# A change to a kernel

A Trainium2 kernel in Tile for eight cores. Each change is traced through the code before it is run; then its result is given, and at the end why.

## The inputs

From the reference program:

~~~python
D_MODEL = 1024
BATCH = 1
SEQ = 2048
DEPTH = 1
N_ATTN_HEADS = 4
ATTN_HEAD_DIM = 64
ATTN_V_DIM = 2 * ATTN_HEAD_DIM
ATTN_WIDTH = N_ATTN_HEADS * ATTN_V_DIM
LRU_WIDTH = D_MODEL - ATTN_WIDTH
LRU_BLOCKS = 8
LRU_BLOCK_DIM = LRU_WIDTH // LRU_BLOCKS
LRU_CONV_WIDTH = 4
LRU_CONV_LEFT = 2
LRU_C = 8.0
N_DIRECTIONS = 2
IN_WIDTH = 3 * ATTN_WIDTH + 2 * LRU_WIDTH
D_FF = 2816
FFN_CONV_WIDTH = 3
FFN_CONV_LEFT = (FFN_CONV_WIDTH - 1) // 2
Q_BLOCK = 128
NORM_EPS = 1e-6
kernel_name = "hymba_diffattn_rglru_convglu_encoder"
_drawn_inputs = setup_float32
def setup_float32(seed: int = 0) -> dict:
    key = jax.random.key(0)
    ks = jax.random.split(key, 24)
    f32 = jnp.float32
    def nrm(k, shape, scale):
        return jax.random.normal(k, shape, f32) * scale
    a0 = jax.random.uniform(ks[12], (DEPTH, N_DIRECTIONS, LRU_WIDTH), f32, 0.9, 0.999)
    s0 = a0 ** (1.0 / LRU_C)
    lru_lambda = jnp.log(s0) - jnp.log1p(-s0)
    return {
        "x": jax.random.normal(ks[0], (BATCH, SEQ, D_MODEL), f32),
        "attn_norm_g": 1.0 + nrm(ks[1], (DEPTH, D_MODEL), 0.02),
        "w_in": nrm(ks[2], (DEPTH, D_MODEL, IN_WIDTH), D_MODEL ** -0.5),
        "lambda_q1": nrm(ks[3], (DEPTH, ATTN_HEAD_DIM), 0.1),
        "lambda_k1": nrm(ks[4], (DEPTH, ATTN_HEAD_DIM), 0.1),
        "lambda_q2": nrm(ks[5], (DEPTH, ATTN_HEAD_DIM), 0.1),
        "lambda_k2": nrm(ks[6], (DEPTH, ATTN_HEAD_DIM), 0.1),
        "subln_g": 1.0 + nrm(ks[7], (DEPTH, ATTN_V_DIM), 0.02),
        "lru_conv_w": nrm(ks[8], (DEPTH, LRU_CONV_WIDTH, LRU_WIDTH), LRU_CONV_WIDTH ** -0.5),
        "lru_conv_b": nrm(ks[9], (DEPTH, LRU_WIDTH), 0.02),
        "lru_w_a": nrm(ks[10], (DEPTH, N_DIRECTIONS, LRU_BLOCKS, LRU_BLOCK_DIM, LRU_BLOCK_DIM), LRU_BLOCK_DIM ** -0.5),
        "lru_b_a": nrm(ks[11], (DEPTH, N_DIRECTIONS, LRU_WIDTH), 0.1),
        "lru_w_x": nrm(ks[13], (DEPTH, N_DIRECTIONS, LRU_BLOCKS, LRU_BLOCK_DIM, LRU_BLOCK_DIM), LRU_BLOCK_DIM ** -0.5),
        "lru_b_x": nrm(ks[14], (DEPTH, N_DIRECTIONS, LRU_WIDTH), 0.1),
        "lru_lambda": lru_lambda,
        "w_out": nrm(ks[15], (DEPTH, D_MODEL, D_MODEL), D_MODEL ** -0.5),
        "ffn_norm_g": 1.0 + nrm(ks[16], (DEPTH, D_MODEL), 0.02),
        "w_up": nrm(ks[17], (DEPTH, D_MODEL, 2 * D_FF), D_MODEL ** -0.5),
        "ffn_conv_w": nrm(ks[18], (DEPTH, FFN_CONV_WIDTH, 2 * D_FF), FFN_CONV_WIDTH ** -0.5),
        "ffn_conv_b": nrm(ks[19], (DEPTH, 2 * D_FF), 0.02),
        "w_down": nrm(ks[20], (DEPTH, D_FF, D_MODEL), D_FF ** -0.5),
        "final_norm_g": 1.0 + nrm(ks[21], (D_MODEL,), 0.02),
    }
def setup_float32(seed=0):
    import zlib
    import numpy as np
    out = dict(_drawn_inputs(seed))
    spreads = {}
    factors = {'lambda_q1': 3.932,
     'lambda_k1': 2.854,
     'lambda_q2': 8.0,
     'subln_g': 5.196,
     'lru_b_a': 5.804,
     'lru_b_x': 4.545,
     'ffn_norm_g': 4.282,
     'ffn_conv_b': 4.373,
     'final_norm_g': 2.746}
    for name, (base, spread) in spreads.items():
        noise = np.random.default_rng([zlib.crc32(name.encode()), seed]).standard_normal(out[name].shape)
        drawn = base * np.exp(spread * noise) if base else spread * noise
        out[name] = __import__('jax').numpy.asarray(drawn.astype(out[name].dtype))
    for name, factor in factors.items():
        out[name] = (out[name] * factor).astype(out[name].dtype)
    return out
def setup_inputs():
    return {k: jnp.asarray(v).astype(jnp.bfloat16) for k, v in setup_float32(0).items()}
~~~

## The kernel

This version passes the check below.

~~~python
import numpy as np
import ml_dtypes
import concourse.bass as bass
import concourse.tile as tile
from concourse import mybir
BF = mybir.dt.bfloat16
F32 = mybir.dt.float32
AF = mybir.ActivationFunctionType
ALU = mybir.AluOpType
AX = mybir.AxisListType
GROUPS = [list(range(8))]
EPS = 1e-6
D = 1024
S = 2048
DFF = 2816
KB = 1024
def input_shard_spec():
    ch = ("core_a", "core_b", "hbm")
    return {
        "lru_conv_w": (None, None, ch),
        "lru_conv_b": (None, ch),
        "lru_w_a": (None, None, ch, None, None),
        "lru_b_a": (None, None, ch),
        "lru_w_x": (None, None, ch, None, None),
        "lru_b_x": (None, None, ch),
        "lru_lambda": (None, None, ch),
    }
def _tables():
    bf = ml_dtypes.bfloat16
    t = np.arange(S)
    hi, lo = (t // 128) * 128.0, (t % 128) * 1.0
    one, zero = np.ones(S), np.zeros(S)
    aug = np.zeros((8, 3, 5, S), np.float32)
    corr = np.zeros((8, 128, 128), np.float32)
    sc = np.zeros((8, 4), np.float32)
    j = np.arange(128)[:, None]
    i = np.arange(128)[None, :]
    for r in range(8):
        c = 8.0 * 2.0 ** (-2 * (r // 2 + 1))
        aug[r, 0] = np.stack([-c * hi, -c * lo, one, one, zero])
        aug[r, 1] = -aug[r, 0]
        aug[r, 1, 2:4] = -1.0
        aug[r, 2] = np.stack([one, one, c * hi, c * lo, one])
        corr[r] = -2.0 * c * np.maximum(j - i, 0)
        sc[r] = [1.0 - r % 2, -(r % 2), 0.0 if r == 0 else 1.0, 0.0 if r == 7 else 1.0]
    return aug.astype(bf), corr.astype(bf), sc
def kernel(tc, ins, outs):
    nc = tc.nc
    with tc.tile_pool(name="sb", bufs=1) as sb, tc.tile_pool(
        name="ps", bufs=1, space=bass.MemoryType.PSUM
    ) as ps:
        ET = mybir.EngineType
        with tc.manual_schedule(engines={ET.PE, ET.Activation, ET.DVE, ET.Pool, ET.SP}):
            _body(tc, nc, ins, outs, sb, ps)
def _body(tc, nc, ins, outs, sb, ps):
    pe, act, dve, pool, sp = nc.tensor, nc.scalar, nc.vector, nc.gpsimd, nc.sync
    cnt = [0]
    def T(shape, dt, off, name):
        cnt[0] += 1
        n = f"{name}_{cnt[0]}"
        return sb.tile(shape, dt, offset=off, name=n, tag=n)
    def P(shape, bank, name, dt=F32):
        cnt[0] += 1
        n = f"{name}_{cnt[0]}"
        return ps.tile(shape, dt, offset=bank * 2048, name=n, tag=n)
    cur = [0]
    def C(shape, dt, name):
        size = int(np.prod(shape[1:])) * (2 if dt == BF else 4)
        size = (size + 31) // 32 * 32
        t = T(shape, dt, cur[0], name)
        cur[0] += size
        return t
    pid = nc.partition_id()
    aug_np, corr_np, sc_np = _tables()
    id_d = nc.inline_tensor(np.eye(128).astype(ml_dtypes.bfloat16), name="id_tab")
    aug_d = nc.inline_tensor(aug_np, name="aug_tab")
    sc_d = nc.inline_tensor(sc_np, name="sc_tab")
    ct_d = nc.inline_tensor(corr_np, name="corr_tab")
    halo_d = nc.dram_tensor("halo_rows", [8, 2, D], BF)
    ident_t = C([128, 128], BF, "ident")
    corr_t = C([128, 128], BF, "corr")
    ident, corr = ident_t[:], corr_t[:]
    ident2t = C([128, 64], BF, "ident2t")
    eps = C([128, 2], F32, "eps")
    sct = C([128, 4], F32, "sct")
    gatt = C([128, 8], BF, "gatt")
    gatt32 = C([128, 8], F32, "gatt32")
    gffn = C([128, 8], BF, "gffn")
    gffn32 = C([128, 8], F32, "gffn32")
    gsub = C([128, 1], BF, "gsub")
    gsub32 = C([128, 1], F32, "gsub32")
    gfin = C([128, D], BF, "gfin")
    cwr = C([44, 4, 128], BF, "cwr")
    cw32 = C([128, 4, 44], F32, "cw32")
    lpar = C([128, 8], BF, "lpar")
    lpar32 = C([128, 8], F32, "lpar32")
    kk = C([128, 6], F32, "kk")
    wga = C([64, 2, 64], BF, "wga")
    wgx = C([64, 2, 64], BF, "wgx")
    dg = C([64, 4, 128], BF, "dg")
    lq = C([128, 4, 64], BF, "lq")
    lp = C([128, 2, 64], F32, "lp")
    ls = C([128, 4], F32, "ls")
    fac = C([128, 1], F32, "fac")
    ssq = C([128, 4], F32, "ssq")
    mhalf = C([128, 4], F32, "mhalf")
    rs = C([128, 16], F32, "rs")
    rso = C([128, 8], F32, "rso")
    fss = C([128, 8], F32, "fss")
    hcol = C([128, 8, 2], BF, "hcol")
    O_WOUT = 9 * KB
    assert cur[0] <= O_WOUT, cur[0]
    O_WUP = O_WOUT + 16 * KB
    O_WDN = O_WUP + 88 * KB
    O_R = O_WDN + 44 * KB
    cur[0] = O_R
    rQ = C([69, 8, 512], BF, "rQ")
    QR = C([69, 8, 256], BF, "QR")
    V = C([128, 16, 129], BF, "V")
    O_PT = cur[0]
    cur[0] += 6 * KB
    oS = [C([128, 8, 128], BF, "oS") for _ in range(2)]
    cS = [C([128, 8, 128], BF, "cS") for _ in range(2)]
    yr = C([128, 4, 256], BF, "yr")
    O_YSD = cur[0]
    ysd = C([64, 8, 256], BF, "ysd")
    xm = C([128, 2, D], BF, "xm")
    O_X2 = cur[0]
    x2 = C([128, 2, D], F32, "x2")
    O_TMP = cur[0]
    rX = T([64, 8, 512], BF, O_X2, "rX")
    win = T([128, 8, 2560], BF, O_WUP, "win")
    o = O_WUP + 44 * KB
    hT = T([128, 8, 256], BF, o, "hT")
    xs = T([128, 2, D], BF, o + 4 * KB, "xs")
    junk = T([128, 2, D], BF, o + 8 * KB, "junk")
    sV = T([128, 8, 2, 129], BF, o + 12 * KB, "sV")
    o = O_WUP + 66 * KB
    sX = T([64, 8, 512], BF, o, "sX")
    sQ = T([64, 8, 512], BF, o + 8 * KB, "sQ")
    x = ins["x"]
    w_in = ins["w_in"]
    for d in range(2):
        hs = slice(64 * d, 64 * d + 64)
        act.dma_start(out=lpar[hs, 7:8], in_=ins["lru_lambda"][:, d, :].rearrange("o c -> c o"))
    sp.dma_start(out=ident, in_=id_d[:, :])
    for t in range(2):
        sp.dma_start(out=xm[:, t, :], in_=x[0, bass.ds(pid * 256 + t * 128, 128), :])
    sp.dma_start(out=gatt[:], in_=ins["attn_norm_g"][0, :].rearrange("(k p) -> p k", p=128))
    def load_win(c0, n):
        sp.dma_start(
            out=win[:, :, c0 : c0 + n], in_=w_in[0, :, c0 : c0 + n].rearrange("(k p) c -> p k c", p=128)
        )
    for c0 in (1536, 2048, 1792, 2304):
        load_win(c0, 256)
    for d in range(2):
        hs = slice(64 * d, 64 * d + 64)
        sp.dma_start(out=lpar[hs, 0:4], in_=ins["lru_conv_w"][0].rearrange("t c -> c t"))
        sp.dma_start(out=lpar[hs, 4:5], in_=ins["lru_conv_b"].rearrange("o c -> c o"))
        sp.dma_start(out=lpar[hs, 5:6], in_=ins["lru_b_a"][:, d, :].rearrange("o c -> c o"))
        sp.dma_start(out=lpar[hs, 6:7], in_=ins["lru_b_x"][:, d, :].rearrange("o c -> c o"))
    sp.dma_start(out=wga[:], in_=ins["lru_w_a"][0, :, 0].rearrange("d i j -> i d j"))
    sp.dma_start(out=wgx[:], in_=ins["lru_w_x"][0, :, 0].rearrange("d i j -> i d j"))
    for i, nm in enumerate(("lambda_q1", "lambda_k1", "lambda_q2", "lambda_k2")):
        sp.dma_start(out=lq[:, i, :], in_=ins[nm][:, :].to_broadcast([128, 64]))
    for c0 in (0, 512, 256, 768):
        load_win(c0, 256)
    load_win(1024, 256)
    load_win(1280, 256)
    pool.dma_start(out=corr, in_=ct_d[bass.ds(pid, 1), :, :].rearrange("o p f -> p (o f)"))
    pool.dma_start(out=sct[:], in_=sc_d[bass.ds(pid, 1), :].to_broadcast([128, 4]))
    warm = T([128, 512], BF, O_PT, "warm")
    dve.memset(warm[:], 0.0)
    dve.memset(eps[:, 0:1], EPS)
    dve.memset(mhalf[:], -0.5)
    dve.memset(sV[:, :, :, 128:129], 1.0)
    xr = T([64, S + 3], BF, O_WDN, "xr")
    dve.memset(xr[:, 0:2], 0.0)
    dve.memset(xr[:, S + 2 : S + 3], 0.0)
    pw = P([128, 512], 7, "pwarm")
    for i in range(14):
        pe.matmul(pw[:], warm[:, 0:128], warm[:], start=True, stop=True)
    dve.tensor_copy(kk[:, 0:1], lpar[:, 7:8])
    act.activation(kk[:, 1:2], kk[:, 0:1], AF.Abs)
    act.activation(kk[:, 1:2], kk[:, 1:2], AF.Exp, scale=-1.0)
    act.activation(kk[:, 1:2], kk[:, 1:2], AF.Ln, bias=1.0)
    def rstd(ap, n, width):
        pool.tensor_scalar(ap, ap, 1.0 / n, EPS, ALU.mult, ALU.add)
        pool.tensor_tensor(ap, ap, mhalf[:, 0:width], ALU.pow)
    act.activation(junk[:, 0, :], xm[:, 0, :], AF.Square, accum_out=ssq[:, 0:1])
    dve.tensor_tensor_reduce(
        junk[:, 1, :], xm[:, 1, :], xm[:, 1, :], 1.0, 0.0, ALU.mult, ALU.add, ssq[:, 1:2]
    )
    dve.tensor_copy(gatt32[:], gatt[:])
    rstd(ssq[:, 0:1], D, 1)
    rstd(ssq[:, 1:2], D, 1)
    for t_, i in ((rQ[64:69, :, 0:256], 0), (QR[64:69, :, :], 1), (rQ[64:69, :, 256:512], 2)):
        pool.dma_start(
            out=t_, in_=aug_d[bass.ds(pid, 1), i, :, :].rearrange("o r (R t) -> (o r) R t", R=8)
        )
    for t in range(2):
        dve.tensor_scalar(xs[:, t, :], xm[:, t, :], ssq[:, t : t + 1], None, ALU.mult)
    for t in range(2):
        tp = P([128, 8, 128], t, "tp", BF)
        for k in range(8):
            pe.transpose(tp[:, k, :], xs[:, t, k * 128 : (k + 1) * 128], ident)
        for k in range(8):
            dst, g = hT[:, k, t * 128 : (t + 1) * 128], gatt32[:, k : k + 1]
            if k % 2:
                act.activation(dst, tp[:, k, :], AF.Copy, scale=g)
            else:
                dve.tensor_scalar(dst, tp[:, k, :], g, None, ALU.mult)
    dve.tensor_scalar(kk[:, 2:3], kk[:, 0:1], -1.0, 0.0, ALU.mult, ALU.max)
    dve.tensor_tensor(kk[:, 3:4], kk[:, 1:2], kk[:, 2:3], ALU.add)
    dve.tensor_scalar(kk[:, 4:5], kk[:, 3:4], -4.0, None, ALU.mult)
    dve.tensor_scalar(kk[:, 5:6], kk[:, 3:4], 4.0, None, ALU.mult)
    kneg, kpos = kk[:, 4:5], kk[:, 5:6]
    nbk = [0]
    def proj(c0, name):
        nbk[0] += 1
        pg = P([128, 256], 4 + nbk[0] % 4, name)
        for k in range(8):
            pe.matmul(pg[:], win[:, k, c0 : c0 + 128], hT[:, k, :], start=k == 0, stop=k == 7)
        return pg
    def proj_qk(m):
        pg = proj(128 * m, "pq")
        for e in range(2):
            dve.tensor_copy(sQ[:, 2 * m + e, 0:256], pg[64 * e : 64 * e + 64, :])
        pg = proj(512 + 128 * m, "pk")
        for e in range(2):
            act.copy(sQ[:, 2 * m + e, 256:512], pg[64 * e : 64 * e + 64, :])
    def proj_v(t):
        nbk[0] += 1
        pv = P([128, 4, 128], 4 + nbk[0] % 4, "pv")
        for k in range(8):
            pe.matmul(
                pv[:], hT[:, k, t * 128 : (t + 1) * 128], win[:, k, 1024:1536], start=k == 0, stop=k == 7
            )
        for c in range(2):
            (act.copy if c else dve.tensor_copy)(sV[:, c::2, t, 0:128], pv[:])
    def alltoall(dst, src, pattern="R p S c -> S p R c", **kw):
        with tc.collective(replica_groups=GROUPS, shared_outs=[dst], sems=1) as cc:
            (recv,) = cc.sems
            cc.remote_dma_broadcast_einops(dst, src, remote_sem=recv, rearrange=pattern, **kw)
            cc.wait_inc(recv, 16, acquire=[dst])
    xcb = T([128, S], BF, O_WDN + 5 * KB, "xcb")
    th_r = T([128, S], F32, O_WDN + 9 * KB, "th_r")
    th_i = T([128, S], BF, O_WDN + 17 * KB, "th_i")
    aa = T([128, S], F32, O_WDN + 21 * KB, "aa")
    tau = T([128, S], BF, O_WDN + 29 * KB, "tau")
    uu = T([128, S], BF, O_WDN + 33 * KB, "uu")
    hh = T([128, S], BF, O_WDN + 9 * KB, "hh")
    def conv(c):
        px = P([128, 512], c % 2, "px")
        for t in range(4):
            pe.matmul(px[:], dg[:, t, :], xr[:, c * 512 + t : c * 512 + t + 512], start=t == 0, stop=t == 3)
        dve.tensor_scalar(xcb[:, c * 512 : c * 512 + 512], px[:], lpar32[:, 4:5], None, ALU.add)
    def gates(c):
        cs = slice(c * 512, (c + 1) * 512)
        for w, i, dst in ((wga, 5, th_r), (wgx, 6, th_i)):
            pr = P([128, 512], i - 3, "pr")
            pe.matmul(pr[:], w[:].rearrange("i d j -> i (d j)"), xcb[0:64, cs], start=True, stop=True)
            act.activation(dst[:, cs], pr[:], AF.Tanh, bias=lpar32[:, i : i + 1], scale=0.5)
        act.activation(aa[:, cs], th_r[:, cs], AF.Exp, bias=kneg, scale=kneg)
        act.activation(tau[:, cs], th_r[:, cs], AF.Tanh, bias=kpos, scale=kpos)
        dve.scalar_tensor_tensor(th_i[:, cs], th_i[:, cs], 1.0, xcb[:, cs], ALU.add, ALU.mult)
        dve.scalar_tensor_tensor(uu[:, cs], aa[:, cs], 0.25, aa[:, cs], ALU.mult, ALU.mult)
        dve.scalar_tensor_tensor(tau[:, cs], uu[:, cs], 0.25, tau[:, cs], ALU.add, ALU.mult)
    for m in range(4):
        pg = proj(1536 + 128 * m, "pxr")
        for e in range(2):
            dve.tensor_copy(sX[:, 2 * m + e, 0:256], pg[64 * e : 64 * e + 64, :])
        pg = proj(2048 + 128 * m, "pgr")
        for e in range(2):
            act.activation(sX[:, 2 * m + e, 256:512], pg[64 * e : 64 * e + 64, :], AF.Gelu_apprx_tanh)
        if m == 2:
            dve.tensor_copy(lpar32[:], lpar[:])
            dve.tensor_scalar(lpar32[:, 5:7], lpar32[:, 5:7], 0.5, None, ALU.mult)
            for h in range(2):
                hs = slice(64 * h, 64 * h + 64)
                dve.tensor_copy(ident2t[hs, :], ident[hs, hs])
                for t in range(4):
                    dve.tensor_scalar(
                        dg[:, t, hs], ident[0:64, 0:64], lpar32[0:64, t : t + 1], None, ALU.mult
                    )
    alltoall(rX[:], sX[:])
    proj_qk(0)
    proj_qk(1)
    dve.tensor_tensor(lp[:], lq[:, 0:4:2, :], lq[:, 1:4:2, :], ALU.mult)
    dve.tensor_reduce(ls[:, 0:2], lp[:], AX.X, ALU.add)
    dve.tensor_copy(xr[:, 2 : S + 2].rearrange("p (R t) -> p R t", R=8), rX[:, :, 0:256])
    proj_qk(2)
    conv(0)
    proj_qk(3)
    conv(1)
    alltoall(rQ[0:64], sQ[:])
    gates(0)
    proj_v(0)
    conv(2)
    gates(1)
    proj_v(1)
    Vr = V[:].rearrange("p (R t) v -> p R (t v)", R=8)
    alltoall(Vr, sV[:].rearrange("p S t v -> p S (t v)"))
    conv(3)
    act.activation(ls[:, 2:4], ls[:, 0:2], AF.Exp)
    dve.tensor_copy(QR[0:64, :, :], rQ[0:64, :, 0:256])
    gates(2)
    gates(3)
    dve.tensor_tensor(ls[:, 0:1], ls[:, 2:3], ls[:, 3:4], ALU.subtract)
    dve.tensor_scalar(ls[:, 1:2], ls[:, 0:1], 0.2, None, ALU.add)
    dve.scalar_tensor_tensor(fac[:], ls[:, 1:2], sct[:, 1:2], sct[:, 0:1], ALU.mult, ALU.add)
    wout = T([128, 8, D], BF, O_WOUT, "wout")
    w_out = ins["w_out"]
    for f in range(4):
        sp.dma_start(out=wout[:, f, :], in_=w_out[0, 128 * f : 128 * f + 128, :])
    for r in range(8):
        sp.dma_start(
            out=wout[16 * r : 16 * r + 16, 4:8, :],
            in_=w_out[0, 512 + 64 * r : 576 + 64 * r, :].rearrange("(f p) n -> p f n", p=16),
        )
    sp.dma_start(out=gffn[:], in_=ins["ffn_norm_g"][0, :].rearrange("(k p) -> p k", p=128))
    sp.dma_start(out=gsub[:], in_=ins["subln_g"].rearrange("o p -> p o"))
    for t in range(3):
        sp.dma_start(out=cwr[:, t, :], in_=ins["ffn_conv_w"][0, t, :].rearrange("(k p) -> k p", p=128))
    sp.dma_start(out=cwr[:, 3, :], in_=ins["ffn_conv_b"][0, :].rearrange("(k p) -> k p", p=128))
    sp.dma_start(out=gfin[:], in_=ins["final_norm_g"].rearrange("(o n) -> o n", o=1).to_broadcast([128, D]))
    wup = []
    for q in range(4):
        w = T([128, 2, 2 * DFF], BF, O_WUP + 22 * KB * q, "wup")
        for k in range(2):
            r0 = (2 * q + k) * 128
            for h in range(2):
                sp.dma_start(
                    out=w[:, k, h * DFF : (h + 1) * DFF],
                    in_=ins["w_up"][0, r0 : r0 + 128, h * DFF : (h + 1) * DFF],
                )
        wup.append(w)
    wdn = [T([128, 11, D], BF, O_WDN + 22 * KB * q, "wdn") for q in range(2)]
    def load_wdn(q):
        for f in range(11):
            r0 = (11 * q + f) * 128
            sp.dma_start(out=wdn[q][:, f, :], in_=ins["w_down"][0, r0 : r0 + 128, :])
    steps = [(par, hf, jp) for par in range(2) for hf in range(2) for jp in range(8)]
    pts, pos = {}, {}
    def scores(g):
        par, hf, jp = steps[g]
        blocks = [par + 2 * (4 * hf + b) for b in range(4)]
        ts = slice(par * 128, par * 128 + 128)
        qv = [rQ[:, 4 * hf : 4 * hf + 4, ts], QR[:, 4 * hf : 4 * hf + 4, ts]]
        s = P([128, 2, 512], 4 * (1 - g % 2), "s")
        for jj in range(2):
            j = 2 * jp + jj
            kt = rQ[:, jp, 256 + jj * 128 : 384 + jj * 128]
            nr = sum(1 for b in blocks if b < j)
            dia = j in blocks
            if nr:
                pe.matmul(
                    s[:, jj, 0 : nr * 128], kt, qv[1][:, 0:nr, :], start=True, stop=True, skip_group_check=True
                )
            if nr < 4:
                pe.matmul(
                    s[:, jj, nr * 128 : 512], kt, qv[0][:, nr:4, :], start=True, stop=not dia,
                    skip_group_check=True,
                )
            if dia:
                pe.matmul(
                    s[:, jj, nr * 128 : nr * 128 + 128], ident, corr, start=False, stop=True,
                    skip_group_check=True,
                )
        pt = T([128, 2, 512], BF, O_PT + 2 * KB * (g % 3), "pt")
        act.activation(pt[:], s[:], AF.Exp, scale=0.125)
        pts[g] = pt
    def pv(g):
        par, hf, jp = steps[g]
        if jp == 0:
            pos[g // 8] = [P([128, 2, 129], 6 + b, "po") for b in range(2)]
        po = pos[g // 8]
        for jj in range(2):
            j = 2 * jp + jj
            for b in range(4):
                pe.matmul(
                    po[b // 2][:, b % 2, :], pts[g][:, jj, b * 128 : (b + 1) * 128], V[:, j, :],
                    start=j == 0 and b % 2 == 0, stop=j == 15, skip_group_check=True,
                )
        if jp == 7:
            g0 = (g // 8) * 4
            for b in range(2):
                r2 = rs[:, g0 + 2 * b : g0 + 2 * b + 2]
                dve.reciprocal(r2, po[b][:, :, 128:129])
                dve.tensor_scalar(r2, r2, fac[:, 0:1], None, ALU.mult)
                for e in range(2):
                    c = 2 * b + e
                    dve.tensor_scalar(
                        oS[par][:, 4 * hf + c, :], po[b][:, e, 0:128], rs[:, g0 + c : g0 + c + 1], None, ALU.mult
                    )
    def attn(g0, g1, fill):
        for g in range(g0, g1):
            if g + 1 < 32:
                scores(g + 1)
            pv(g)
            for fn in fill.get(g, ()):
                fn()
    def lru_sqrt():
        for c in range(4):
            cs = slice(c * 512, (c + 1) * 512)
            act.activation(tau[:, cs], tau[:, cs], AF.Sqrt)
            dve.tensor_tensor(uu[:, cs], tau[:, cs], th_i[:, cs], ALU.mult)
        dve.tensor_tensor_scan(hh[0:64, :], aa[0:64, :], uu[0:64, :], 0.0, ALU.mult, ALU.add)
        dve.tensor_tensor_scan(
            hh[64:128, ::-1], aa[64:128, ::-1], uu[64:128, ::-1], 0.0, ALU.mult, ALU.add
        )
    def lru_out(c):
        py = P([64, 2, 256], 2 + c % 2, "py")
        pe.matmul(py[:], ident2t[:], hh[:, c * 512 : (c + 1) * 512], start=True, stop=True)
        dve.tensor_tensor(
            ysd[:, 2 * c : 2 * c + 2, :], py[:], rX[:, 2 * c : 2 * c + 2, 256:512], ALU.mult
        )
    def lru_send():
        alltoall(yr[:], ysd[:], "R (f p) S c -> S (R p) f c", sizes=dict(f=4))
    hf1 = T([128, 8, 128], BF, O_TMP, "hf1")
    hf2 = T([128, 8, 134], BF, O_YSD, "hf2")
    class Mix:
        def __init__(self, t):
            ob = O_WDN + 22 * KB + 7 * KB * t
            self.t = t
            self.od = T([128, 4, 128], BF, ob, "od")
            self.osq = T([128, 4, 128], BF, ob + KB, "osq")
            self.onT = T([128, 4, 128], BF, ob + 2 * KB, "onT")
            self.hs = T([128, D], BF, ob + 3 * KB, "hs")
            self.xq = T([128, D], BF, ob + 5 * KB, "xq")
        def a(self):
            t, od = self.t, self.od
            dve.tensor_tensor(od[:], cS[t][:, 0:8:2, :], cS[t][:, 1:8:2, :], ALU.add)
            self.ro = rso[:, 4 * t : 4 * t + 4]
            for h in range(4):
                if t == 0:
                    dve.tensor_tensor_reduce(
                        self.osq[:, h, :], od[:, h, :], od[:, h, :], 1.0, 0.0, ALU.mult, ALU.add,
                        self.ro[:, h : h + 1],
                    )
                else:
                    act.activation(self.osq[:, h, :], od[:, h, :], AF.Square, accum_out=self.ro[:, h : h + 1])
            rstd(self.ro, 128, 4)
        def b(self):
            od = self.od
            for h in range(4):
                dve.tensor_scalar(od[:, h, :], od[:, h, :], self.ro[:, h : h + 1], None, ALU.mult)
            tq = P([128, 4, 128], 2, "tq", BF)
            for h in range(4):
                pe.transpose(tq[:, h, :], od[:, h, :], ident)
            if self.t == 0:
                dve.tensor_scalar(self.onT[:], tq[:], gsub32[:, 0:1], None, ALU.mult)
            else:
                act.activation(self.onT[:], tq[:], AF.Copy, scale=gsub32[:, 0:1])
        def c(self, i):
            t = self.t
            if i == 0:
                self.px2 = P([128, 2, 512], 2, "px2")
            ts = slice(t * 128, (t + 1) * 128)
            h = i // 2
            for f in range(4 * (i % 2), 4 * (i % 2) + 4):
                lhs = yr[:, f, ts] if f < 4 else self.onT[:, f - 4, :]
                pe.matmul(
                    self.px2[:, h, :], lhs, wout[:, (f + 4) % 8, h * 512 : (h + 1) * 512], start=f == 0, stop=f == 7
                )
            if i % 2:
                hsl = slice(h * 512, (h + 1) * 512)
                dve.tensor_tensor(x2[:, t, hsl], self.px2[:, h, :], xm[:, t, hsl], ALU.add)
        def d(self):
            t = self.t
            self.ss = fss[:, t : t + 1]
            if t == 0:
                dve.tensor_tensor_reduce(
                    self.xq[:], x2[:, t, :], x2[:, t, :], 1.0, 0.0, ALU.mult, ALU.add, self.ss
                )
            else:
                act.activation(self.xq[:], x2[:, t, :], AF.Square, accum_out=self.ss)
            rstd(self.ss, D, 1)
        def e(self):
            t, hs = self.t, self.hs
            if t == 0:
                dve.tensor_scalar(hs[:], x2[:, t, :], self.ss, None, ALU.mult)
            else:
                act.activation(hs[:], x2[:, t, :], AF.Copy, scale=self.ss)
        def f(self):
            tp = P([128, 8, 128], 2, "tpn", BF)
            for k in range(8):
                pe.transpose(tp[:, k, :], self.hs[:, k * 128 : (k + 1) * 128], ident)
            for k in range(8):
                g = gffn32[:, k : k + 1]
                if self.t == 0:
                    dve.tensor_scalar(hf1[:, k, :], tp[:, k, :], g, None, ALU.mult)
                elif k % 2:
                    dve.tensor_scalar(hf2[:, k, 5:133], tp[:, k, :], g, None, ALU.mult)
                else:
                    act.activation(hf2[:, k, 5:133], tp[:, k, :], AF.Copy, scale=g)
    def ffn_params():
        pc = P([128, 4, 44], 3, "pc", BF)
        for i in range(4):
            pe.transpose(pc[:, i, :], cwr[:, i, :], ident[0:44, 0:44])
        dve.tensor_copy(cw32[:], pc[:])
        dve.tensor_copy(gffn32[:], gffn[:])
        dve.tensor_scalar(gsub32[:], gsub[:], 0.8, None, ALU.mult)
    scores(0)
    fill = {0: [lru_sqrt], 8: [lambda: lru_out(0), lambda: lru_out(1)], 9: [lambda: lru_out(2), lambda: lru_out(3)],
            10: [lru_send], 12: [ffn_params]}
    attn(0, 16, fill)
    alltoall(cS[0][:], oS[0][:])
    m0, m1 = Mix(0), Mix(1)
    attn(16, 32, {18: [m0.a], 20: [m0.b], 22: [lambda: m0.c(0)], 23: [lambda: m0.c(1)], 24: [lambda: m0.c(2)],
                  25: [lambda: m0.c(3)], 26: [m0.d], 28: [m0.e], 29: [m0.f]})
    alltoall(cS[1][:], oS[1][:])
    load_wdn(0)
    gt1 = T([128, 22, 128], BF, O_R, "gt1")
    gt2 = T([128, 22, 132], BF, O_R + 6 * KB, "gt2")
    nfb = [0]
    def up(hsrc, n, gt, g0, fill):
        m = n - 2
        prev = None
        def finish(f, ac, gl):
            act.activation(gl[:, 0:m], ac[:, 0, 0:m], AF.Gelu_apprx_tanh)
            pool.tensor_tensor(gt[:, f, g0 : g0 + m], gl[:, 0:m], ac[:, 1, 0:m], ALU.mult)
        for f in range(22):
            nfb[0] += 1
            i = nfb[0]
            pu = P([128, 2, n], (0, 1, 4, 5)[i % 4], "pu")
            ac = T([128, 2, 132], F32, O_PT + 1056 * (i % 4), "ac")
            gl = T([128, 132], BF, O_PT + 4224 + 288 * (i % 4), "gl")
            fis = (f, f + 22)
            for half, fi in enumerate(fis):
                for k in range(8):
                    pe.matmul(
                        pu[:, half, :], wup[k // 2][:, k % 2, fi * 128 : (fi + 1) * 128], hsrc[:, k, :],
                        start=k == 0, stop=k == 7,
                    )
            for half, fi in enumerate(fis):
                act.activation(
                    ac[:, half, 0:m], pu[:, half, 1 : m + 1], AF.Identity,
                    bias=cw32[:, 3, fi : fi + 1], scale=cw32[:, 1, fi : fi + 1],
                )
            for tap in (0, 2):
                for half, fi in enumerate(fis):
                    dve.scalar_tensor_tensor(
                        ac[:, half, 0:m], pu[:, half, tap : tap + m], cw32[:, tap, fi : fi + 1], ac[:, half, 0:m],
                        ALU.mult, ALU.add,
                    )
            if prev:
                finish(*prev)
            prev = (f, ac, gl)
            for fn in fill.get(f, ()):
                fn()
        finish(*prev)
    def halo():
        with tc.collective(replica_groups=GROUPS, shared_outs=[halo_d[:, :, :]], sems=2) as cc:
            for i, src in enumerate((m0.hs[0:1, :], m1.hs[127:128, :])):
                cc.remote_dma_broadcast_einops(
                    halo_d[:, i, :], src, remote_sem=cc.sems[i], repeat="R p c -> S (R p) c"
                )
                cc.wait_inc(cc.sems[i], 16, acquire=[halo_d[:, i, :]])
        with nc.allow_non_contiguous_dma(reason="halo"):
            for i, off in ((0, 7), (1, 1)):
                sp.dma_start(
                    out=hcol[:, :, i],
                    in_=halo_d[bass.ds((pid + off) % 8, 1), 1 - i, :].rearrange("o (k p) -> p (o k)", p=128),
                )
        load_wdn(1)
    def halo_in():
        for i, col in ((0, 0), (1, 133)):
            dve.scalar_tensor_tensor(
                hf2[:, :, col], hcol[:, :, i], sct[:, 2 + i : 3 + i], gffn32[:], ALU.mult, ALU.mult
            )
        dve.tensor_copy(hf2[:, :, 1:3], hf1[:, :, 0:2])
        dve.tensor_copy(hf2[:, :, 3:5], hf1[:, :, 126:128])
    up(hf1, 128, gt1, 1, {1: [m1.a], 3: [m1.b], 5: [lambda: m1.c(0)], 6: [lambda: m1.c(1)], 7: [lambda: m1.c(2)],
                          8: [lambda: m1.c(3)], 10: [m1.d], 12: [m1.e, halo], 14: [m1.f], 20: [halo_in]})
    up(hf2, 134, gt2, 0, {})
    pool.tensor_copy(gt1[:, :, 0:128:127], gt2[:, :, 0:4:3])
    for t in (1, 0):
        gsrc = gt2[:, :, 4:132] if t else gt1
        pd = P([128, 2, 512], 6 if t else 2, "pd")
        xo = T([128, D], F32, O_WUP + 4 * KB * t, "xo")
        jk = T([128, D], BF, O_WUP + 8 * KB + 2 * KB * t, "jk")
        fin = T([128, D], BF, O_WUP + 12 * KB + 2 * KB * t, "fin")
        ev = T([128, 8, D], BF, O_WUP + 20 * KB + 16 * KB * t, "ev")
        fs = fss[:, 2 + 3 * t : 5 + 3 * t]
        for h in range(2):
            hsl = slice(h * 512, (h + 1) * 512)
            for f in range(22):
                pe.matmul(
                    pd[:, h, :], gsrc[:, f, :], wdn[f // 11][:, f % 11, hsl], start=f == 0, stop=f == 21
                )
            dve.tensor_tensor(xo[:, hsl], pd[:, h, :], x2[:, t, hsl], ALU.add)
            act.activation(jk[:, hsl], xo[:, hsl], AF.Square, accum_out=fs[:, h : h + 1])
        dve.tensor_tensor(fs[:, 2:3], fs[:, 0:1], fs[:, 1:2], ALU.add)
        rstd(fs[:, 2:3], D, 1)
        dve.scalar_tensor_tensor(fin[:], xo[:], fs[:, 2:3], gfin[:], ALU.mult, ALU.mult)
        with tc.collective(replica_groups=GROUPS, shared_outs=[ev[:]], sems=1) as cc:
            (recv,) = cc.sems
            cc.remote_dma_broadcast_einops(ev[:], fin[:], remote_sem=recv, repeat="R p f -> S p R f")
            cc.wait_inc(recv, 16, acquire=[ev[:]])
        nc.sync.dma_start(
            out=outs[0][0].rearrange("(r t p) n -> t p r n", r=8, t=2)[t], in_=ev[:]
        )
~~~

## The check

Each version is built for the chip and then run in the instruction-level simulator with its race detector on. The run must end, and the outputs must be finite and agree with the reference within bounds. A version can fail by a data race, a semaphore race, a deadlock, NaN or inf, wrong values, a read of memory that it has not written, or a refusal by the build. The simulator fills memory that was never written with NaN and refuses most reads of bytes that still belong to an earlier tile. Tile gives a tile its slot at its first write; tiles of one tag take their slots in the order in which the code first writes them, while other ready work may be reordered; a deadlock over slots is found when the kernel is built.

## Change 1, to the kernel above

~~~diff
--- before.py
+++ after.py
@@ -95,9 +95,9 @@
     lpar = C([128, 8], BF, "lpar")
     lpar32 = C([128, 8], F32, "lpar32")
     kk = C([128, 6], F32, "kk")
-    wga = C([64, 2, 64], BF, "wga")
-    wgx = C([64, 2, 64], BF, "wgx")
-    dg = C([64, 4, 128], BF, "dg")
+    wga = C([128, 2, 64], BF, "wga")
+    wgx = C([128, 2, 64], BF, "wgx")
+    dg = C([128, 4, 128], BF, "dg")
     lq = C([128, 4, 64], BF, "lq")
     lp = C([128, 2, 64], F32, "lp")
     ls = C([128, 4], F32, "ls")
@@ -114,8 +114,8 @@
     O_WDN = O_WUP + 88 * KB
     O_R = O_WDN + 44 * KB
     cur[0] = O_R
-    rQ = C([69, 8, 512], BF, "rQ")
-    QR = C([69, 8, 256], BF, "QR")
+    rQ = C([128, 8, 512], BF, "rQ")
+    QR = C([128, 8, 256], BF, "QR")
     V = C([128, 16, 129], BF, "V")
     O_PT = cur[0]
     cur[0] += 6 * KB
@@ -153,16 +153,6 @@
         )
     for c0 in (1536, 2048, 1792, 2304):
         load_win(c0, 256)
-    for d in range(2):
-        hs = slice(64 * d, 64 * d + 64)
-        sp.dma_start(out=lpar[hs, 0:4], in_=ins["lru_conv_w"][0].rearrange("t c -> c t"))
-        sp.dma_start(out=lpar[hs, 4:5], in_=ins["lru_conv_b"].rearrange("o c -> c o"))
-        sp.dma_start(out=lpar[hs, 5:6], in_=ins["lru_b_a"][:, d, :].rearrange("o c -> c o"))
-        sp.dma_start(out=lpar[hs, 6:7], in_=ins["lru_b_x"][:, d, :].rearrange("o c -> c o"))
-    sp.dma_start(out=wga[:], in_=ins["lru_w_a"][0, :, 0].rearrange("d i j -> i d j"))
-    sp.dma_start(out=wgx[:], in_=ins["lru_w_x"][0, :, 0].rearrange("d i j -> i d j"))
-    for i, nm in enumerate(("lambda_q1", "lambda_k1", "lambda_q2", "lambda_k2")):
-        sp.dma_start(out=lq[:, i, :], in_=ins[nm][:, :].to_broadcast([128, 64]))
     for c0 in (0, 512, 256, 768):
         load_win(c0, 256)
     load_win(1024, 256)
@@ -174,12 +164,14 @@
     dve.memset(eps[:, 0:1], EPS)
     dve.memset(mhalf[:], -0.5)
     dve.memset(sV[:, :, :, 128:129], 1.0)
-    xr = T([64, S + 3], BF, O_WDN, "xr")
-    dve.memset(xr[:, 0:2], 0.0)
-    dve.memset(xr[:, S + 2 : S + 3], 0.0)
+    xr = T([128, S + 3], BF, O_WDN, "xr")
+    for t_ in (wga, wgx, dg):
+        dve.memset(t_[64:128], 0.0)
     pw = P([128, 512], 7, "pwarm")
-    for i in range(14):
-        pe.matmul(pw[:], warm[:, 0:128], warm[:], start=True, stop=True)
+    def warmup(n):
+        for _ in range(n):
+            pe.matmul(pw[:], warm[:, 0:128], warm[:], start=True, stop=True)
+    warmup(16)
     dve.tensor_copy(kk[:, 0:1], lpar[:, 7:8])
     act.activation(kk[:, 1:2], kk[:, 0:1], AF.Abs)
     act.activation(kk[:, 1:2], kk[:, 1:2], AF.Exp, scale=-1.0)
@@ -194,10 +186,25 @@
     dve.tensor_copy(gatt32[:], gatt[:])
     rstd(ssq[:, 0:1], D, 1)
     rstd(ssq[:, 1:2], D, 1)
+    pool.memset(rQ[64:128], 0.0)
+    pool.memset(QR[64:128], 0.0)
     for t_, i in ((rQ[64:69, :, 0:256], 0), (QR[64:69, :, :], 1), (rQ[64:69, :, 256:512], 2)):
         pool.dma_start(
             out=t_, in_=aug_d[bass.ds(pid, 1), i, :, :].rearrange("o r (R t) -> (o r) R t", R=8)
         )
+    for d in range(2):
+        hs = slice(64 * d, 64 * d + 64)
+        pool.dma_start(out=lpar[hs, 0:4], in_=ins["lru_conv_w"][0].rearrange("t c -> c t"))
+        pool.dma_start(out=lpar[hs, 4:5], in_=ins["lru_conv_b"].rearrange("o c -> c o"))
+        pool.dma_start(out=lpar[hs, 5:6], in_=ins["lru_b_a"][:, d, :].rearrange("o c -> c o"))
+        pool.dma_start(out=lpar[hs, 6:7], in_=ins["lru_b_x"][:, d, :].rearrange("o c -> c o"))
+    pool.dma_start(out=wga[0:64], in_=ins["lru_w_a"][0, :, 0].rearrange("d i j -> i d j"))
+    pool.dma_start(out=wgx[0:64], in_=ins["lru_w_x"][0, :, 0].rearrange("d i j -> i d j"))
+    for i, nm in enumerate(("lambda_q1", "lambda_k1", "lambda_q2", "lambda_k2")):
+        pool.dma_start(out=lq[:, i, :], in_=ins[nm][:, :].to_broadcast([128, 64]))
+    pool.memset(xr[64:128, :], 0.0)
+    pool.memset(xr[0:64, 0:2], 0.0)
+    pool.memset(xr[0:64, S + 2 : S + 3], 0.0)
     for t in range(2):
         dve.tensor_scalar(xs[:, t, :], xm[:, t, :], ssq[:, t : t + 1], None, ALU.mult)
     for t in range(2):
@@ -210,6 +217,7 @@
                 act.activation(dst, tp[:, k, :], AF.Copy, scale=g)
             else:
                 dve.tensor_scalar(dst, tp[:, k, :], g, None, ALU.mult)
+    warmup(6)
     dve.tensor_scalar(kk[:, 2:3], kk[:, 0:1], -1.0, 0.0, ALU.mult, ALU.max)
     dve.tensor_tensor(kk[:, 3:4], kk[:, 1:2], kk[:, 2:3], ALU.add)
     dve.tensor_scalar(kk[:, 4:5], kk[:, 3:4], -4.0, None, ALU.mult)
@@ -259,7 +267,7 @@
         cs = slice(c * 512, (c + 1) * 512)
         for w, i, dst in ((wga, 5, th_r), (wgx, 6, th_i)):
             pr = P([128, 512], i - 3, "pr")
-            pe.matmul(pr[:], w[:].rearrange("i d j -> i (d j)"), xcb[0:64, cs], start=True, stop=True)
+            pe.matmul(pr[:], w[:].rearrange("i d j -> i (d j)"), xcb[:, cs], start=True, stop=True)
             act.activation(dst[:, cs], pr[:], AF.Tanh, bias=lpar32[:, i : i + 1], scale=0.5)
         act.activation(aa[:, cs], th_r[:, cs], AF.Exp, bias=kneg, scale=kneg)
         act.activation(tau[:, cs], th_r[:, cs], AF.Tanh, bias=kpos, scale=kpos)
@@ -281,14 +289,14 @@
                 dve.tensor_copy(ident2t[hs, :], ident[hs, hs])
                 for t in range(4):
                     dve.tensor_scalar(
-                        dg[:, t, hs], ident[0:64, 0:64], lpar32[0:64, t : t + 1], None, ALU.mult
+                        dg[0:64, t, hs], ident[0:64, 0:64], lpar32[0:64, t : t + 1], None, ALU.mult
                     )
     alltoall(rX[:], sX[:])
     proj_qk(0)
     proj_qk(1)
     dve.tensor_tensor(lp[:], lq[:, 0:4:2, :], lq[:, 1:4:2, :], ALU.mult)
     dve.tensor_reduce(ls[:, 0:2], lp[:], AX.X, ALU.add)
-    dve.tensor_copy(xr[:, 2 : S + 2].rearrange("p (R t) -> p R t", R=8), rX[:, :, 0:256])
+    dve.tensor_copy(xr[0:64, 2 : S + 2].rearrange("p (R t) -> p R t", R=8), rX[:, :, 0:256])
     proj_qk(2)
     conv(0)
     proj_qk(3)
@@ -309,8 +317,15 @@
     dve.tensor_tensor(ls[:, 0:1], ls[:, 2:3], ls[:, 3:4], ALU.subtract)
     dve.tensor_scalar(ls[:, 1:2], ls[:, 0:1], 0.2, None, ALU.add)
     dve.scalar_tensor_tensor(fac[:], ls[:, 1:2], sct[:, 1:2], sct[:, 0:1], ALU.mult, ALU.add)
+    sp.dma_start(out=gffn[:], in_=ins["ffn_norm_g"][0, :].rearrange("(k p) -> p k", p=128))
+    sp.dma_start(out=gsub[:], in_=ins["subln_g"].rearrange("o p -> p o"))
+    for t in range(3):
+        sp.dma_start(out=cwr[:, t, :], in_=ins["ffn_conv_w"][0, t, :].rearrange("(k p) -> k p", p=128))
+    sp.dma_start(out=cwr[:, 3, :], in_=ins["ffn_conv_b"][0, :].rearrange("(k p) -> k p", p=128))
+    sp.dma_start(out=gfin[:], in_=ins["final_norm_g"].rearrange("(o n) -> o n", o=1).to_broadcast([128, D]))
     wout = T([128, 8, D], BF, O_WOUT, "wout")
     w_out = ins["w_out"]
+    pool.tensor_copy(wout[0:1, 0, 0:1], V[0:1, 0, 0:1])
     for f in range(4):
         sp.dma_start(out=wout[:, f, :], in_=w_out[0, 128 * f : 128 * f + 128, :])
     for r in range(8):
@@ -318,28 +333,17 @@
             out=wout[16 * r : 16 * r + 16, 4:8, :],
             in_=w_out[0, 512 + 64 * r : 576 + 64 * r, :].rearrange("(f p) n -> p f n", p=16),
         )
-    sp.dma_start(out=gffn[:], in_=ins["ffn_norm_g"][0, :].rearrange("(k p) -> p k", p=128))
-    sp.dma_start(out=gsub[:], in_=ins["subln_g"].rearrange("o p -> p o"))
-    for t in range(3):
-        sp.dma_start(out=cwr[:, t, :], in_=ins["ffn_conv_w"][0, t, :].rearrange("(k p) -> k p", p=128))
-    sp.dma_start(out=cwr[:, 3, :], in_=ins["ffn_conv_b"][0, :].rearrange("(k p) -> k p", p=128))
-    sp.dma_start(out=gfin[:], in_=ins["final_norm_g"].rearrange("(o n) -> o n", o=1).to_broadcast([128, D]))
-    wup = []
-    for q in range(4):
-        w = T([128, 2, 2 * DFF], BF, O_WUP + 22 * KB * q, "wup")
-        for k in range(2):
-            r0 = (2 * q + k) * 128
-            for h in range(2):
-                sp.dma_start(
-                    out=w[:, k, h * DFF : (h + 1) * DFF],
-                    in_=ins["w_up"][0, r0 : r0 + 128, h * DFF : (h + 1) * DFF],
-                )
-        wup.append(w)
+    wup = [T([128, 2, 2 * DFF], BF, O_WUP + 22 * KB * q, "wup") for q in range(4)]
     wdn = [T([128, 11, D], BF, O_WDN + 22 * KB * q, "wdn") for q in range(2)]
-    def load_wdn(q):
-        for f in range(11):
-            r0 = (11 * q + f) * 128
-            sp.dma_start(out=wdn[q][:, f, :], in_=ins["w_down"][0, r0 : r0 + 128, :])
+    def load_wup(i, after):
+        k, h = i // 2, i % 2
+        dst = wup[k // 2][:, k % 2, h * DFF : (h + 1) * DFF]
+        pool.tensor_copy(dst[0:1, 0:1], after)
+        sp.dma_start(out=dst, in_=ins["w_up"][0, k * 128 : k * 128 + 128, h * DFF : (h + 1) * DFF])
+    def load_wdn(f, after):
+        dst = wdn[f // 11][:, f % 11, :]
+        pool.tensor_copy(dst[0:1, 0:1], after)
+        sp.dma_start(out=dst, in_=ins["w_down"][0, f * 128 : f * 128 + 128, :])
     steps = [(par, hf, jp) for par in range(2) for hf in range(2) for jp in range(8)]
     pts, pos = {}, {}
     def scores(g):
@@ -375,13 +379,15 @@
         if jp == 0:
             pos[g // 8] = [P([128, 2, 129], 6 + b, "po") for b in range(2)]
         po = pos[g // 8]
-        for jj in range(2):
-            j = 2 * jp + jj
-            for b in range(4):
-                pe.matmul(
-                    po[b // 2][:, b % 2, :], pts[g][:, jj, b * 128 : (b + 1) * 128], V[:, j, :],
-                    start=j == 0 and b % 2 == 0, stop=j == 15, skip_group_check=True,
-                )
+        for b2 in range(2):
+            for jj in range(2):
+                j = 2 * jp + jj
+                for e in range(2):
+                    b = 2 * b2 + e
+                    pe.matmul(
+                        po[b2][:, e, :], pts[g][:, jj, b * 128 : (b + 1) * 128], V[:, j, :],
+                        start=j == 0 and e == 0, stop=j == 15, skip_group_check=True,
+                    )
         if jp == 7:
             g0 = (g // 8) * 4
             for b in range(2):
@@ -397,6 +403,8 @@
         for g in range(g0, g1):
             if g + 1 < 32:
                 scores(g + 1)
+            if g % 2 == 0:
+                load_wup(g // 2, pts[g][0:1, 0, 0:1])
             pv(g)
             for fn in fill.get(g, ()):
                 fn()
@@ -510,7 +518,6 @@
     attn(16, 32, {18: [m0.a], 20: [m0.b], 22: [lambda: m0.c(0)], 23: [lambda: m0.c(1)], 24: [lambda: m0.c(2)],
                   25: [lambda: m0.c(3)], 26: [m0.d], 28: [m0.e], 29: [m0.f]})
     alltoall(cS[1][:], oS[1][:])
-    load_wdn(0)
     gt1 = T([128, 22, 128], BF, O_R, "gt1")
     gt2 = T([128, 22, 132], BF, O_R + 6 * KB, "gt2")
     nfb = [0]
@@ -524,8 +531,8 @@
             nfb[0] += 1
             i = nfb[0]
             pu = P([128, 2, n], (0, 1, 4, 5)[i % 4], "pu")
-            ac = T([128, 2, 132], F32, O_PT + 1056 * (i % 4), "ac")
-            gl = T([128, 132], BF, O_PT + 4224 + 288 * (i % 4), "gl")
+            ac = T([128, 2, 132], F32, O_R + 12 * KB + 1056 * (i % 6), "ac")
+            gl = T([128, 132], BF, O_R + 12 * KB + 6336 + 288 * (i % 6), "gl")
             fis = (f, f + 22)
             for half, fi in enumerate(fis):
                 for k in range(8):
@@ -563,7 +570,6 @@
                     out=hcol[:, :, i],
                     in_=halo_d[bass.ds((pid + off) % 8, 1), 1 - i, :].rearrange("o (k p) -> p (o k)", p=128),
                 )
-        load_wdn(1)
     def halo_in():
         for i, col in ((0, 0), (1, 133)):
             dve.scalar_tensor_tensor(
@@ -571,8 +577,14 @@
             )
         dve.tensor_copy(hf2[:, :, 1:3], hf1[:, :, 0:2])
         dve.tensor_copy(hf2[:, :, 3:5], hf1[:, :, 126:128])
-    up(hf1, 128, gt1, 1, {1: [m1.a], 3: [m1.b], 5: [lambda: m1.c(0)], 6: [lambda: m1.c(1)], 7: [lambda: m1.c(2)],
-                          8: [lambda: m1.c(3)], 10: [m1.d], 12: [m1.e, halo], 14: [m1.f], 20: [halo_in]})
+    def wd(f0, f1):
+        def run():
+            for f in range(f0, f1):
+                load_wdn(f, m1.hs[0:1, 0:1] if f >= 11 else cS[1][0:1, 0, 0:1])
+        return run
+    up(hf1, 128, gt1, 1, {3: [m1.a], 5: [m1.b, wd(0, 3)], 7: [lambda: m1.c(0), wd(3, 6)], 8: [lambda: m1.c(1)],
+                          9: [lambda: m1.c(2)], 10: [lambda: m1.c(3)], 11: [m1.d, wd(6, 11)], 13: [m1.e, halo], 14: [m1.f],
+                          20: [halo_in, wd(11, 22)]})
     up(hf2, 134, gt2, 0, {})
     pool.tensor_copy(gt1[:, :, 0:128:127], gt2[:, :, 0:4:3])
     for t in (1, 0):
~~~

### Trace

1. The hunks, in order.
 - `wga`, `wgx`, `dg`, `rQ`, `QR` and `xr` grow to 128 partitions. Bytes per partition do not change.
 - The loads of `lpar` columns 0:7, `wga`, `wgx` and `lq` move from the SP queue to the Pool queue.
 - Zero fills are added on DVE and Pool for partitions 64:128. The warm-up on bank 7 becomes `warmup(16)` plus `warmup(6)`.
 - `gates` contracts over all of `xcb`. The writes to `dg` and `xr` name rows 0:64.
 - The small FFN loads come before `wout`, and one Pool copy from `V` into `wout` precedes the `wout` loads.
 - `load_wup(i, after)` and `load_wdn(f, after)` put a one-element Pool copy before each DMA. The `wup` loads are spread over attention steps.
 - The `pv` loops become bank-major.
 - `ac` and `gl` rotate over six places at `O_R + 12 * KB`.
 - The fill table of the first `up` is shifted and calls `wd(0,3)`, `wd(3,6)`, `wd(6,11)` and `wd(11,22)`.

2. Contraction over 128 rows: does any row hold unwritten bytes? `dve.memset(t_[64:128], 0.0)` fills the upper rows of the three weights. The lower rows of `wga` and `wgx` come by DMA into `[0:64]`, and `dg[0:64, t, hs]` is written for both halves and four taps. `xcb` has all 128 rows because `px` has 128 outputs. For `xr`, Pool zeroes rows 64:128, columns 0:2 and column 2050 of rows 0:64, and the DVE copy fills columns 2 to 2049. Every read row is written.

3. `rQ` and `QR`: `pool.memset(rQ[64:128], 0.0)` precedes the table DMAs into rows 64:69 in code, and Tile orders the two writes by their overlap. Rows 69:128 stay zero, rows 0:64 of `rQ` arrive by the exchange, and rows 0:64 of `QR` by the DVE copy. The extra products are zero times zero.

4. The loads moved to Pool: who reads before they land? `kk[:, 0:1]` reads only `lpar` column 7, still loaded from the ACT queue. `lpar32` copies the whole of `lpar` at `m == 2`, later in code than every load. `lq` is read after `proj_qk(1)`. The transfers neither transpose in the crossbar nor touch PSUM, so the Pool queue may carry them.

5. The warm-up: `pw` is in bank 7. `proj` uses `4 + nbk % 4`, so its banks run 5, 6, 7, 4. The first claim of bank 7 by `proj` follows `warmup(6)` in code. `warm` lies at `O_PT`, first reused by `pt`, later still.

6. The `pv` order: for step 0, bank 6 takes (j=0,e=0) with start, then (0,1), (1,0), (1,1); bank 7 does the same. Could the start at j=0 destroy a partial sum? The Trainium skill (PSUM) says such a first matmul clears the written-bits of its whole bank over the quadrants it writes. It is the first in each bank, so e=1 finds clear bits and overwrites. At jp=7 all four end with stop at j=15.

7. `load_wup`: g=0 gives i=0 (k=0, h=0), g=16 gives i=8 (k=4, h=0), g=30 gives i=15 (k=7, h=1). All sixteen parts are loaded. `pts[g]` is written by `scores(g)` before the copy at g. Destinations overlay `win`, `hT`, `sV`, `sX` and `sQ`, whose uses are all earlier in code; the source `pt` lies at `O_PT`, outside the `wup` region. The waits all point backward, and the DMA overwrites the marker element. The `wout` marker is alike: it reads `V` after its exchange, and `wout` lies apart.

8. `ac` and `gl`: `O_R` holds `rQ` 8192 and `QR` 4096 bytes, so `V` starts at 12288 and ends at 16416; `pt` runs to 22560. Six `ac` end at 12288 + 6336 = 18624, and six `gl` at 18624 + 1728 = 20352. `gt2` ends at 6144 + 5808 = 11952. The new places cover `V` and parts of `pt`, both last read by `pv(31)`, before the first `up`. No overlap with a live tile here.

9. `load_wdn` for f = 0 to 10: `wdn[0]` covers `O_WDN` to `O_WDN + 22 KB`. It overlays `xr`, `xcb`, `th_r`, `th_i`, `hh` and the first part of `aa`, all finished in the first half of attention. The source `cS[1][0:1, 0, 0:1]` lies in the `O_R` region, outside the destination, and is written by the exchange before `up`. These eleven loads can go ahead.

10. `load_wdn` for f = 11 to 21: the call is `load_wdn(f, m1.hs[0:1, 0:1] if f >= 11 else cS[1][0:1, 0, 0:1])`. Where is the source? For `Mix(1)`, `ob = O_WDN + 22 * KB + 7 * KB * t` is `O_WDN + 29 KB`, and `hs` at `ob + 3 * KB` fills 32 KB to 34 KB after `O_WDN`. Where is the destination tile? `wdn[1]` is at `O_WDN + 22 KB`, with 11 × 1024 × 2 bytes = 22 KB, so it ends at 44 KB. `m1.hs` lies wholly inside it.

11. Is the overlap harmless because only element 0 is written? The marker for f=11 writes at 22 KB, away from 32 KB, but the slot belongs to the whole tile `wdn[1]`. Its first write is `pool.tensor_copy(dst[0:1, 0:1], after)` for f=11, since nothing earlier writes `wdn[1]`. That instruction must get the slot, which needs `m1.hs` released. The release depends on every accessor of `m1.hs`: `e`, `halo`, `f`, and also the marker copies of f=11 to 21. The f=11 copy therefore waits for a release that waits for that same copy. The ten copies after it read `m1.hs` too, and stand behind it in Pool's order.

12. Could an earlier claim break the cycle? In the old code `load_wdn(1)` wrote `wdn[1]` by DMA from DRAM and read no tile in that range, so the release needed only earlier readers. In the new code the only writers of `wdn[1]` are the marker copies and their DMAs, each DMA following its marker. No line copies `m1.hs` elsewhere, so the cycle stays open to nothing.

13. The rest of `up`: `m1.e` at f=13 writes `hs`, `halo` follows, `m1.f` at f=14 reads it, and `halo_in` at f=20 comes before `wd(11,22)`. That order is sound, and does not remove the self-dependence.

14. Weighing: the zero rows, bank order and moved scratch close. The certain fault is the first write of `wdn[1]`, which needs the space of `m1.hs` while reading it. It holds on every schedule. If the slot were granted regardless, the later markers would read bytes given to another tile, but the slot wait comes first. The forecast is a deadlock over slots, found at the build.

Verdict before the run: it deadlocks (chance of passing: 4 in 100).

### Result

The version deadlocked.

~~~text
concourse.bass_interp.DeadlockException: Deadlock detected!
Tile wdn_98_613 (needed by I-1911, InstTensorCopy from kernel.py::345) is waiting for a slot of tag 'wdn_98' (without tag= or offset=, a tile's tag is its name) of pool 'sb' (bufs=1); live tiles on the bytes of that tag's free slots: hs_152_932.
Tile ac_275_2069 (needed by I-2087, InstActivation from kernel.py::544) is waiting for a slot of tag 'ac_275' (without tag= or offset=, a tile's tag is its name) of pool 'sb' (bufs=1); live tiles on the bytes of that tag's free slots: ac_257_1881.
Tile pu_286_2176 (needed by I-2179, InstMatmult from kernel.py::539) is waiting for a slot of tag 'pu_286' (without tag= or offset=, a tile's tag is its name) of pool 'ps' (bufs=1); live tiles on the bytes of that tag's free slots: pu_274_2068.
If tiles on the same bytes must be live at the same time, give one of them other bytes, for example with offset= or a larger ring window.
Core 0, ins I-1912, InstDMACopy from kernel.py::346 deadlocked waiting for instruction I-1911, InstTensorCopy from kernel.py::345 to complete in instruction I-1912
Core 0, ins I-1913, InstTensorCopy from kernel.py::345 deadlocked waiting for instruction I-1911, InstTensorCopy from kernel.py::345 to start in instruction I-1913
Core 0, ins I-1914, InstDMACopy from kernel.py::346 deadlocked waiting for instruction I-1913, InstTensorCopy from kernel.py::345 to complete in instruction I-1914
Core 0, ins I-1914, InstDMACopy from kernel.py::346 deadlocked waiting for instruction I-1912, InstDMACopy from kernel.py::346 to start in instruction I-1914
Core 0, ins I-1915, InstTensorCopy from kernel.py::345 deadlocked waiting for instruction I-1913, InstTensorCopy from kernel.py::345 to start in instruction I-1915
Core 0, ins I-1916, InstDMACopy from kernel.py::346 deadlocked waiting for instruction I-1914, InstDMACopy from kernel.py::346 to start in instruction I-1916
Core 0, ins I-1918, InstDMACopy from kernel.py::346 deadlocked waiting for instruction
~~~

## Trying a fix

Steps 10 and 11 found this fault: `wdn_98_613` is `wdn[1]`, I-1911 its f=11 marker copy, `hs_152_932` is `m1.hs`. A repair needs a marker source outside `wdn[1]`; `hf2`, written by `m1.f` from `m1.hs`, keeps the intended delay.

~~~diff
--- before.py
+++ after.py
@@ -581,5 +581,5 @@
         def run():
             for f in range(f0, f1):
-                load_wdn(f, m1.hs[0:1, 0:1] if f >= 11 else cS[1][0:1, 0, 0:1])
+                load_wdn(f, hf2[0:1, 0, 5:6] if f >= 11 else cS[1][0:1, 0, 0:1])
         return run
     up(hf1, 128, gt1, 1, {3: [m1.a], 5: [m1.b, wd(0, 3)], 7: [lambda: m1.c(0), wd(3, 6)], 8: [lambda: m1.c(1)],
~~~

`hf2` lies at `O_YSD`, outside both `wdn` tiles, and `m1.f` writes its column 5 at f=14, six steps before the markers. All accessors of `m1.hs` then stand before the first write of `wdn[1]`, so its release no longer waits for a marker. The `ac` and `pu` waits in the message should clear with the Pool queue. No byte is added; the remaining risk is a second fault in the exchanges or late loads, hidden until now. Chance of passing: 88 in 100.

The patched version passed the check.

The pass confirms that the markers' read of `m1.hs` closed the cycle; the patched version was not run on a chip. The patch removes the fault and gives up no part of the change: `wdn[1]` must wait for the last use of `m1.hs`, in `m1.f`, whatever the marker reads. Placing `m1.hs` on bytes outside `wdn[1]` would be another mend, not tried.

## Why change 1 failed

The rule that decides the case comes from the message and from slot placement: an instruction that makes the first write of a tile cannot read a tile still live on the same bytes, because the slot waits for that very read. Before the change, `load_wdn(1)` was a plain DMA from DRAM. It read no tile on those bytes, so its wait for the slot could end.

On a chip. The build stops while the instructions are being ordered, so no program exists and nothing reaches a chip.

The trace in hindsight. Steps 10 and 11 decided it, with the right bytes and the right self-dependence. Step 12 is false where it says the old "release needed only earlier readers". The old `load_wdn(1)` stood at the end of `halo`, at f=12, while `m1.f`, which reads `m1.hs`, came at f=14. The old loads could wait on SP because the PE transposes of `m1.f` did not depend on them. Step 12 is also false where it says "No line copies `m1.hs` elsewhere": `halo` sends its row 127 to `halo_d`, and `m1.f` transposes it into PSUM. Neither breaks the cycle, which stands because the markers read `m1.hs` itself.

The failing run settles the slot question of step 11: the slot is not granted early. The second hazard named in step 14, later markers reading bytes already given away, did not arise; in the patched version no marker reads `m1.hs`. Its pass also supports the closures of steps 2 to 9, in the simulator.

To carry over. When an instruction makes the first write of a tile, as a marker copy before a load may, compute the byte ranges of that tile and of each whole tile the instruction reads. If a tile it reads shares any byte with the tile it first writes, the instruction waits for a release that includes its own read.
